# A change to a kernel

A Trainium2 kernel in raw Bass. Each change is traced through the code before it is run; then its result is given, and at the end why.

## The inputs

From the reference program:

~~~python
D_MODEL = 1024
BATCH = 1
SEQ = 128
DEPTH = 2
DEC_BATCH = 1
DEC_SEQ = 512
PAST_LEN = 256
GRID_W = 64
EPS = 1e-6
ROPE_THETA = 10000.0
BLOCK = 128
N_BRANCH = 3
A_HEADS = 8
A_NOPE = 64
A_ROPE = 32
A_QK = A_NOPE + A_ROPE
A_V = 64
Q_LORA = 384
KV_LORA = 256
B_GROUPS = 8
B_WIDTH = 512
B_CHUNK = 128
C_HEADS = 8
C_KV_HEADS = 2
C_GROUP = C_HEADS // C_KV_HEADS
C_HEAD_DIM = 64
WINDOW = 128
P_HEADS = 8
N_KEYS = 128
N_EXPERTS = N_KEYS * N_KEYS
P_QDIM = 256
P_TOPK = 16
TOKEN_BLOCK = 128
IN_SIZES = (Q_LORA, KV_LORA, A_ROPE, 2 * B_WIDTH, C_HEADS * C_HEAD_DIM,
            C_KV_HEADS * C_HEAD_DIM, C_KV_HEADS * C_HEAD_DIM, N_BRANCH * D_MODEL)
IN_DIM = sum(IN_SIZES)
IN_OFFSETS = tuple(sum(IN_SIZES[:i + 1]) for i in range(len(IN_SIZES) - 1))
kernel_name = 'hybrid_diffusion_prefix_trunk_step'
~~~

The reference program's inputs, by name, type and shape:

~~~text
x_prompt: float32 [1, 128, 1024]
x_sample: float32 [1, 512, 1024]
c: float32 [1, 1024]
cache_mla_ckv: float32 [1, 2, 256, 256]
cache_mla_krope: float32 [1, 2, 256, 32]
cache_swa_k: float32 [1, 2, 256, 2, 64]
cache_swa_v: float32 [1, 2, 256, 2, 64]
c_ctx: float32 [1024]
w_mod: float32 [2, 1024, 6144]
b_mod: float32 [2, 6144]
g_attn_norm: float32 [2, 1024]
w_in: float32 [2, 1024, 5536]
g_q_lora: float32 [2, 384]
w_uq: float32 [2, 384, 768]
g_kv_lora: float32 [2, 256]
w_ukv: float32 [2, 256, 1024]
g_qk_a_q: float32 [2, 96]
g_qk_a_k: float32 [2, 96]
w_o_a: float32 [2, 512, 1024]
g_v_b: float32 [2, 512]
w_s_b: float32 [2, 8, 128, 128]
b_s_b: float32 [2, 8, 128]
w_o_b: float32 [2, 512, 1024]
g_qk_c_q: float32 [2, 64]
g_qk_c_k: float32 [2, 64]
sink_c: float32 [2, 8]
w_o_c: float32 [2, 512, 1024]
w_out: float32 [2, 1024, 1024]
g_ffn_norm: float32 [2, 1024]
w_pq: float32 [2, 1024, 2048]
peer_keys: float32 [2, 8, 2, 128, 128]
peer_u: float32 [2, 16384, 1024]
peer_v: float32 [2, 16384, 1024]
~~~

## The kernel

This version passes the check below. Parts that the changes do not touch are left out, as marked.

~~~python
from contextlib import ExitStack
import concourse.bass as bass
from concourse import mybir
ALU = mybir.AluOpType
ACT = mybir.ActivationFunctionType
AX = mybir.AxisListType
F32 = mybir.dt.float32
U32 = mybir.dt.uint32
P = 128
D = 1024
L = 2
NT = 5
NKT = NT + 2
DK = D // P
EPS = 1e-6
H = 8
NOPE, ROPE, AQK = 64, 32, 96
QL, KVL = 384, 256
CD, CKV = 64, 2
TOPK = 16
NEXP = 128 * 128
SLOTS = H * TOPK
NEG = -1e30
LOW = -3.0e38
GAINS = {}
# ... lines 26 to 29 left out
NG = _at
UNIT = 2048
NU = 5
UNITS = ([(("mod", b, k), 2048) for b in range(12) for k in range(2)]
# ... lines 34 to 45 left out
UNO = {}
# ... lines 47 to 50 left out
WTOTAL = _at
# ... lines 52 to 88 left out
STEPS = tensor_steps()
ONE = ("mod", "kv", "cq", "ukv", "u", "uq", "v", "vm", "qc", "kc", "g", "p", "o")
TWO = ("hT", "ckvT", "kaT", "cqT", "kcT", "qT", "s", "PT", "oT", "mT", "pq")
ONES = [s for s in STEPS if s[0] in ONE]
PAIRS = [s for s in STEPS if s[0] in TWO]
ONE_NO = {s: j for j, s in enumerate(ONES)}
PAIR_NO = {s: j for j, s in enumerate(PAIRS)}
NB1, NB2 = 2, 3
LAST_USE = {}
# ... lines 98 to 103 left out
NORMS = ([(("n", 0), NT, D)] + [(("ckv", i), 1, KVL) for i in range(NT)] + [(("cq", i), 1, QL) for i in range(NT)]
# ... lines 105 to 107 left out
NORM_AT = {}
# ... lines 109 to 112 left out
NSTAT = _at
def a_keys(i):
    return [0] if i == 0 else list(range(1, NKT))
def c_keys(i):
    return [0] if i == 0 else [NT, NT + 1] + [t for t in (i - 1, i, i + 1) if 1 <= t < NT]
def unit_keys(u):
    i, r = divmod(u, 2 * H)
    return a_keys(i) if r < H else c_keys(i)
RING = 8
GRP = 4
BODY = 32
TURNS = SLOTS // BODY
NGRP = BODY // GRP
class Signal:
    def __init__(self, sem, layer):
        self.sem, self.layer = sem, layer
    def at(self, l, n):
        return l * self.layer + n
def build(nc, ins, outs):
    with ExitStack() as ctx:
        sb = lambda n, s, d=F32: ctx.enter_context(nc.sbuf_tensor(n, s, d))
        def signal(name, layer):
            return Signal(ctx.enter_context(nc.semaphore(name)), layer)
# ... lines 136 to 138 left out
        big = sb("big", [P, 7168 + 3584])
# ... lines 140 to 153 left out
        base = sb("base", [P, 1])
# ... lines 155 to 158 left out
        scr = lambda a, n: arena[:, S0 + a:S0 + a + n]
# ... lines 160 to 174 left out
        kaT = big[0:AQK, 0:7168].rearrange("p (h t) -> p h t", h=H)
        va = big[:, 7168:].rearrange("p (t n) -> p t n", t=NKT)
        merged = big[:, 0:NT * D].rearrange("p (t n) -> p t n", t=NT)
        g1 = big[:, 5120:7168].rearrange("p (s n) -> p s n", s=2)
        rows = big[:, 0:4096].rearrange("p (s a n) -> p s a n", s=2, a=2)
        grow = big[:, 4096:5120]
        pqT = big[:, 0:16 * NT * P].rearrange("p (q t) -> p q t", q=16)
        kcT = kcv[0:CD, 0:1792].rearrange("p (g t) -> p g t", g=CKV)
        vc = kcv[:, 1792:2688].rearrange("p (t n) -> p t n", t=NKT)
        g2 = kcv[:, 0:2048].rearrange("p (s n) -> p s n", s=2)
        modrow = z[0:2, :, :].rearrange("p t n -> p (t n)")[:, 0:6144]
        zflat = z[:, :, :].rearrange("p t n -> p (t n)")
        h2 = zflat[:, 0:NT * D].rearrange("p (t n) -> p t n", t=NT)
        keys = zflat[:, 5120:7168].rearrange("p (q n) -> p q n", q=16)
        oT = [z[:, i, 0:1536].rearrange("p (k t) -> p k t", k=12) for i in range(NT)]
        ring = [arena[:, r * 2 * D:(r + 1) * 2 * D] for r in range(RING)]
        T0 = RING * 2 * D - S0
        cand = scr(T0, 2048)
        v16 = scr(T0 + 2048, 256)
        i16 = scr(T0 + 2304, 256).bitcast(U32)
        i16f = scr(T0 + 2560, 256)
        tmpk = [zflat[:, 7168 + 256 * r:7168 + 256 * (r + 1)] for r in range(2)]
        cv = zflat[:, 7680:7808]
        ci = zflat[:, 7808:7936].bitcast(U32)
        cab = zflat[:, 7936:8192].bitcast(U32)
        cabf = zflat[:, 8192:8448]
        sel = zflat[:, 8448:8704]
        esum = zflat[:, 8704:8712]
        iota = zflat[:, 8712:8728]
        idx = [scr(T0 + 2816 + 128 * r, 128).bitcast(U32) for r in range(2)]
        gate = [scr(T0 + 3072 + 128 * r, 128) for r in range(2)]
        ihead = scr(T0 + 3328, BODY).bitcast(U32)
        ghead = scr(T0 + 3360, BODY)
        dots = scr(T0 + 3392, BODY)
        gel = scr(T0 + 3424, BODY)
        wts = scr(T0 + 3456, BODY)
        diag = [scr(T0 + 3488 + P * r, P) for r in range(RING)]
        assert T0 + 3488 + RING * P <= 6240
        ps = ctx.enter_context(nc.psum_tensor("ps", [P, 8, 512], F32))
        one = [ps[:, b, :] for b in range(NB1)]
        pair = [ps[:, 2 + 2 * b:4 + 2 * b, :].rearrange("p a n -> p (a n)") for b in range(NB2)]
        acc = [ps[:, 0:2, :].rearrange("p a n -> p (a n)"), pair[2]]
        modd = nc.dram_tensor("mod_rows", [2, 6144], F32, kind="Internal").ap()
        def uses(n, total, b):
            return (total - b + n - 1) // n
# ... lines 220 to 230 left out
        pair_free = [signal(f"pair_free{b}", uses(NB2, len(PAIRS), b)) for b in range(NB2)]
# ... lines 232 to 235 left out
        keys_in = signal("keys_in", 16)
# ... lines 237 to 269 left out
        oT_ready = signal("oT_ready", 2 * NT)
        sg_ready = signal("sg_ready", 6 * NT)
        merge_done = signal("merge_done", 6 * NT)
        mT_ready = signal("mT_ready", NT)
        pq_ready = signal("pq_ready", 16)
        scores_full = signal("scores_full", 2 * NT)
        scores_used = signal("scores_used", 2 * NT)
        cv_ready = signal("cv_ready", NT)
        ce_ready = signal("ce_ready", NT)
        idx_ready = signal("idx_ready", NT)
        head_ready = signal("head_ready", NT * TURNS)
        g_land = [signal(f"g_land{r}", 16 * NT * SLOTS // RING) for r in range(RING)]
        dots_ready = signal("dots_ready", NT * SLOTS // GRP)
        gel_ready = signal("gel_ready", NT * SLOTS // GRP)
        wts_ready = signal("wts_ready", NT * SLOTS // GRP)
        diag_ready = signal("diag_ready", NT * SLOTS)
        slot_used = signal("slot_used", NT * SLOTS + RING)
# ... lines 287 to 289 left out
        waits_passed = signal("waits_passed", 0)
        def alone(eng):
            eng.sem_inc(waits_passed.sem, 1)
        def unit_ap(l, n):
            _, at, size = UNO[n]
            row = ins["weights"][bass.ds(l, 1), at:at + P * size]
            return row.rearrange("a (p n) -> (a p) n", p=P)
        def unit_in(name, k, shape):
            i, _, size = UNO[name]
            return wring[i % NU][:, 0:size].rearrange("p (k n) -> p k n", k=shape)
        def one_of(step):
            return one[ONE_NO[step] % NB1]
        def pair_of(step):
            return pair[PAIR_NO[step] % NB2]
# ... lines 304 to 328 left out
        def _(pool):
            nc.gpsimd.memset(zeros[:], 0.0)
            nc.gpsimd.memset(mhalf[:], -0.5)
            nc.gpsimd.memset(ones[:], 1.0)
            nc.gpsimd.memset(base[:], 0.0).then_inc(const_ready.sem, 1)
            pool.wait_ge(const_ready.sem, 1)
            alone(pool)
            with pool.Fori(0, L) as l:
                for e, (key, cols, width) in enumerate(NORMS):
                    _, at, _, _ = NORM_AT[key]
                    pool.wait_ge(ss_ready.sem, ss_ready.at(l, e + 1))
                    alone(pool)
                    nc.gpsimd.tensor_scalar(ss[:, at:at + cols], ss[:, at:at + cols], 1.0 / width, EPS,
                                            ALU.mult, ALU.add).then_inc(mid_ready.sem, 1)
                    pool.wait_ge(mid_ready.sem, mid_ready.at(l, e + 1))
                    alone(pool)
                    nc.gpsimd.tensor_tensor(rstd[:, at:at + cols], ss[:, at:at + cols],
                                            mhalf[:].to_broadcast([P, cols]), ALU.pow).then_inc(rstd_ready.sem, 1)
                pool.wait_ge(pair_full.sem, pair_full.at(l, len(PAIRS)))
                alone(pool)
                for i in range(NT):
                    with pool.Fori(0, TURNS) as t:
                        pool.wait_ge(head_ready.sem, l * head_ready.layer + t + (i * TURNS + 1))
                        alone(pool)
                        for s in range(BODY):
                            pool.wait_ge(slot_used.sem, l * slot_used.layer + t * BODY + (i * SLOTS + s + 1))
                            alone(pool)
                            pool.indirect_dma_start(
                                out=ring[s % RING], out_offset=None, in_=ins["experts"],
                                in_offset=bass.IndirectOffsetOnAxis(ap=ihead[:, s:s + 1], axis=0)
                            ).then_inc(g_land[s % RING].sem, 16)
                pool.drain().then_inc(layer_end.sem, 1)
                pool.wait_ge(layer_end.sem, layer_end.at(l, 5))
                alone(pool)
        @block.tensor
        def _(pe):
            MM = nc.tensor.matmul
            TR = nc.tensor.transpose
# ... lines 367 to 369 left out
            with pe.Fori(0, L) as l:
                landed = set()
                def unit(name, k):
                    n = UNO[name][0]
                    if name not in landed:
                        landed.add(name)
                        pe.wait_ge(w_land[n % NU].sem, w_land[n % NU].at(l, 16 * (n // NU + 1)))
                    return unit_in(name, 0, k)
                def project(dst, i, name, cols):
                    for k in range(DK):
                        w = unit((name[0], name[1], k // 4), 4)
                        last = MM(dst[:, 0:cols], hT[:, k, i * P:(i + 1) * P], w[:, k % 4, :], start=k == 0, stop=k == DK - 1)
                    return last
                for step in STEPS:
# ... lines 384 to 389 left out
                    elif step in PAIR_NO:
                        j = PAIR_NO[step]
                        if j >= NB2:
                            pe.wait_ge(pair_free[j % NB2].sem, pair_free[j % NB2].at(l, j // NB2))
                        dst = pair_of(step)
                    if kind == "mod":
# ... lines 396 to 525 left out
                    elif kind == "g":
                        t = step[2]
                        if step == ("g", 0, 0):
                            pe.wait_ge(o_moved.sem, o_moved.at(l, 2 * NT))
                        project(dst, t, ("gate", i), 512).then_inc(one_full.sem, 1)
                    elif kind == "p":
                        t, b = step[2], i // 2
# ... lines 533 to 551 left out
                            pe.wait_ge(hT_ready.sem, hT_ready.at(l, 2 * NT))
                        w = unit(("pq", i // 2, 0), 16)
                        for a, b in ((0, 512), (512, NT * P)):
                            for k in range(DK):
                                last = MM(dst[:, a:b], w[:, i % 2 * 8 + k, :], hT[:, k, a:b], start=k == 0, stop=k == DK - 1)
                        last.then_inc(pair_full.sem, 1)
                def key_scores(i):
                    if i == 0:
                        pe.wait_ge(pq_ready.sem, pq_ready.at(l, 16))
                        pe.wait_ge(keys_in.sem, keys_in.at(l, 16))
                        for b in range(NB2):
                            pe.wait_ge(pair_free[b].sem, pair_free[b].at(l, pair_free[b].layer))
                    for half in range(2):
                        if i:
                            pe.wait_ge(scores_used.sem, scores_used.at(l, 2 * (i - 1) + half + 1))
                        for q in range(8):
                            last = MM(pair[half][:, q * P:(q + 1) * P], pqT[:, 8 * half + q, i * P:(i + 1) * P], keys[:, 8 * half + q, :], start=True, stop=True)
                        last.then_inc(scores_full.sem, 1)
                pe.drain().then_inc(slot_used.sem, RING)
                key_scores(0)
                for i in range(NT):
                    if i + 1 < NT:
                        key_scores(i + 1)
                    a = acc[i % 2]
                    if i >= 2:
                        pe.wait_ge(acc_used.sem, acc_used.at(l, i - 1))
                    if i == 0:
                        for b in range(NB1):
                            pe.wait_ge(one_free[b].sem, one_free[b].at(l, one_free[b].layer))
                    for c in range(2):
                        MM(a[:, c * 512:(c + 1) * 512], zeros[:], h2[:, i, c * 512:(c + 1) * 512], start=True, stop=False)
                    with pe.Fori(0, TURNS) as t:
                        for s in range(BODY):
                            pe.wait_ge(diag_ready.sem, l * diag_ready.layer + t * BODY + (i * SLOTS + s + 1))
                            for c in range(2):
                                last = MM(a[:, c * 512:(c + 1) * 512], diag[s % RING], ring[s % RING][:, D + c * 512:D + (c + 1) * 512], start=False, stop=False)
                            last.then_inc(slot_used.sem, 1)
                    for c in range(2):
                        last = MM(a[:, c * 512:(c + 1) * 512], zeros[:], h2[:, i, c * 512:(c + 1) * 512], start=False, stop=True)
# ... lines 591 to 594 left out
        def _(act):
            A = nc.scalar.activation
# ... lines 597 to 602 left out
            with act.Fori(0, L) as l:
# ... lines 604 to 616 left out
                for step in STEPS:
# ... lines 618 to 624 left out
                    if kind == "hT":
                        phase, i = step[1:]
                        act.wait_ge(full.sem, full.at(l, j + 1))
                        A(hT[:, :, i * P:(i + 1) * P], src.rearrange("p (k t) -> p k t", k=DK), ACT.Copy).then_inc(freed.sem, 1)
                        act.drain().then_inc(hT_ready.sem, 1)
                        if step == ("hT", 0, NT - 1):
# ... lines 631 to 677 left out
                    elif kind == "kc":
                        act.wait_ge(full.sem, full.at(l, j + 1))
                        A(kcb[i], src[:, 0:128], ACT.Copy)
                        A(vc[:, i, :], src[:, 128:256], ACT.Copy).then_inc(freed.sem, 1)
                        act.drain().then_inc(kc_in.sem, 1)
                    elif kind == "kcT":
                        act.wait_ge(full.sem, full.at(l, j + 1))
                        A(kcT[:, :, i * P:(i + 1) * P], src[0:CD, 0:256].rearrange("p (g t) -> p g t", g=CKV), ACT.Copy).then_inc(freed.sem, 1)
                        act.drain().then_inc(kcT_ready.sem, 1)
                        if i == 0:
                            act.dma_start(outs["new_swa_k"][0, bass.ds(l, 1)].rearrange("a p g n -> (a p) (g n)"), kcb[0]).then_inc(kv_stored.sem, 16)
                            act.dma_start(outs["new_swa_v"][0, bass.ds(l, 1)].rearrange("a p g n -> (a p) (g n)"), vc[:, 0, :]).then_inc(kv_stored.sem, 16)
                        if i == NT - 1:
                            act.wait_ge(kv_stored.sem, kv_stored.at(l, 32))
                    elif kind == "qT":
                        w = AQK if i % 2 == 0 else CD
                        act.wait_ge(full.sem, full.at(l, j + 1))
                        A(qTb[i % 2][0:w, :], src[0:w, :], ACT.Copy).then_inc(freed.sem, 1)
                        act.drain().then_inc(qT_ready.sem, 1)
                    elif kind == "s":
                        n = len(unit_keys(i)) * P + i % (2 * H) // H
                        act.wait_ge(max_ready.sem, max_ready.at(l, i + 1))
                        if i >= 2:
                            act.wait_ge(pair_full.sem, pair_full.at(l, PAIR_NO[("PT", i - 2)] + 1))
                        A(pb[i % 2][:, 0:n], src[:, 0:n], ACT.Exp, bias=negm[:, i:i + 1], accum_out=rsum[:, i:i + 1]).then_inc(freed.sem, 1)
                        act.drain().then_inc(exp_ready.sem, 1)
                    elif kind == "oT":
                        n = 8 if step[2] == 0 else 4
                        act.wait_ge(full.sem, full.at(l, j + 1))
                        A(oT[i][:, 8 * step[2]:8 * step[2] + n, :], src[:, 0:n * P].rearrange("p (k t) -> p k t", k=n), ACT.Copy).then_inc(freed.sem, 1)
                        act.drain().then_inc(oT_ready.sem, 1)
                        if step == ("oT", NT - 1, 1):
# ... lines 710 to 712 left out
                    elif kind == "g":
                        n = i * NT + step[2]
                        act.wait_ge(full.sem, full.at(l, j + 1))
                        if n >= 2:
                            act.wait_ge(merge_done.sem, merge_done.at(l, n - 1))
                        A(sg[n % 2], src, ACT.Sigmoid).then_inc(freed.sem, 1)
                        act.drain().then_inc(sg_ready.sem, 1)
                    elif kind == "mT":
                        act.wait_ge(full.sem, full.at(l, j + 1))
                        if i >= 2:
                            act.wait_ge(one_full.sem, one_full.at(l, ONE_NO[("o", i - 2, 1)] + 1))
                        A(mT[i % 2], src, ACT.Copy).then_inc(freed.sem, 1)
                        act.drain().then_inc(mT_ready.sem, 1)
                        if i == NT - 1:
                            act.dma_start(grow, row("g_norm")[:, D:2 * D].partition_broadcast(P).rearrange("p a n -> p (a n)")).then_inc(rows_in.sem, 16)
                            for s in range(2):
                                for a, c in ((0, 4), (1, 3)):
                                    act.dma_start(rows[:, s, a, :], modd[s:s + 1, c * D:(c + 1) * D].partition_broadcast(P).rearrange("p a n -> p (a n)")).then_inc(rows_in.sem, 16)
                            act.dma_start(keys, row("keysT").rearrange("a p q n -> (a p) q n")).then_inc(keys_in.sem, 16)
                    elif kind == "pq":
                        act.wait_ge(full.sem, full.at(l, j + 1))
                        A(pqT[:, i, :], src[:, 0:NT * P], ACT.Copy).then_inc(freed.sem, 1)
                        act.drain().then_inc(pq_ready.sem, 1)
                def gate_exp(i):
                    act.wait_ge(cv_ready.sem, cv_ready.at(l, i + 1))
                    A(gate[i % 2], gate[i % 2], ACT.Exp).then_inc(ce_ready.sem, 1)
                gate_exp(0)
                for i in range(NT):
                    if i + 1 < NT:
                        gate_exp(i + 1)
                    with act.Fori(0, TURNS) as t:
                        for g in range(NGRP + 1):
                            n = i * SLOTS // GRP + g
                            if g < NGRP:
                                act.wait_ge(dots_ready.sem, l * dots_ready.layer + t * NGRP + (n + 1))
                                A(gel[:, g * GRP:(g + 1) * GRP], dots[:, g * GRP:(g + 1) * GRP], ACT.Gelu_apprx_tanh).then_inc(gel_ready.sem, 1)
                            if g:
                                act.wait_ge(wts_ready.sem, l * wts_ready.layer + t * NGRP + n)
                                for s in range((g - 1) * GRP, g * GRP):
                                    act.wait_ge(slot_used.sem, l * slot_used.layer + t * BODY + (i * SLOTS + s + 1))
                                    A(diag[s % RING], ident[:], ACT.Copy, scale=wts[:, s:s + 1]).then_inc(diag_ready.sem, 1)
                act.drain().then_inc(layer_end.sem, 1)
                act.wait_ge(layer_end.sem, layer_end.at(l, 5))
        @block.vector
        def _(dve):
            V = nc.vector
            TT, TS, STT = V.tensor_tensor, V.tensor_scalar, V.scalar_tensor_tensor
            dve.wait_ge(cond_ready.sem, 1)
            cflat = cond[:].rearrange("p k s -> p (k s)")
            TT(cflat, cflat, sq[:, 0:2 * DK], ALU.mult).then_inc(cond_ready.sem, 1)
            dve.wait_ge(x_in.sem, 16 * NT)
            dve.wait_ge(const_in.sem, 16 * 3)
            dve.wait_ge(const_ready.sem, 1)
            with dve.Fori(0, L) as l:
                def gain(name, heads):
                    a, n = GAINS[name]
                    return gains[:, a:a + n].unsqueeze(1).to_broadcast([P, heads, n])
                def stat(key):
                    e, at, cols, _ = NORM_AT[key]
                    return e, ss[:, at:at + cols], rstd[:, at:at + cols]
                def squares(key, src, width):
                    e, s, _ = stat(key)
                    V.tensor_tensor_reduce(out=sq[:, 0:width], in0=src, in1=src, scale=1.0, scalar=0.0,
                                           op0=ALU.mult, op1=ALU.add, accum_out=s).then_inc(ss_ready.sem, 1)
                def head_squares(key, src3, heads, n):
                    e, s, _ = stat(key)
                    t = sq[:, 0:heads * n].rearrange("p (h n) -> p h n", h=heads)
                    TT(t, src3, src3, ALU.mult)
                    dve.drain()
                    V.tensor_reduce(s, t, AX.X, ALU.add).then_inc(ss_ready.sem, 1)
                def wait_rstd(key):
                    e, _, r = stat(key)
                    dve.wait_ge(rstd_ready.sem, rstd_ready.at(l, e + 1))
                    return r
                def head_norm(key, src3, heads, n, gname):
                    r = wait_rstd(key)
                    TT(src3, src3, r.unsqueeze(2).to_broadcast([P, heads, n]), ALU.mult)
                    dve.drain()
                    TT(src3, src3, gain(gname, heads), ALU.mult)
                    dve.drain()
                def rotate(src3, heads, half, tile, at):
                    c = rope[:, tile - 1, at:at + half].unsqueeze(1).to_broadcast([P, heads, half])
                    s = rope[:, tile - 1, at + half:at + 2 * half].unsqueeze(1).to_broadcast([P, heads, half])
# ... lines 796 to 920 left out
                for step in STEPS:
# ... lines 922 to 926 left out
                    elif kind == "PT":
# ... lines 928 to 930 left out
                        if i >= 2:
                            dve.wait_ge(o_done.sem, o_done.at(l, i - 1))
                        V.tensor_copy(ptb[i % 2][:, 0:n], pair_of(step)[:, 0:n]).then_inc(pair_free[j % NB2].sem, 1)
                        dve.drain().then_inc(pt_ready.sem, 1)
                    elif kind == "O" and i % H == H - 1:
# ... lines 936 to 942 left out
                        TT(otok[:, 512 * m:512 * (m + 1)].rearrange("p (h n) -> p h n", h=H),
                           one[m].rearrange("p (h n) -> p h n", h=H), r.unsqueeze(2).to_broadcast([P, H, 64]), ALU.mult).then_inc(o_moved.sem, 1)
                    elif kind == "p":
                        bc, t = step[1:]
# ... lines 947 to 952 left out
                        if b == 0:
                            TT(m, one_of(step), sg[n % 2], ALU.mult).then_inc(one_free[j % NB1].sem, 1)
                            dve.drain().then_inc(merge_done.sem, 1)
                        else:
                            TT(sq[:, 0:512], one_of(step), sg[n % 2], ALU.mult).then_inc(one_free[j % NB1].sem, 1)
                            dve.drain()
                            TT(m, m, sq[:, 0:512], ALU.add).then_inc(merge_done.sem, 1)
                            dve.drain()
                    elif kind == "o":
# ... lines 962 to 965 left out
                        dve.wait_ge(one_full.sem, one_full.at(l, j + 1))
                        TT(sq[:, 0:512], one_of(step), g1[:, min(i, 1), c * 512:(c + 1) * 512], ALU.mult).then_inc(one_free[j % NB1].sem, 1)
                        dve.drain()
                        xs = x[:, i, c * 512:(c + 1) * 512]
# ... lines 970 to 974 left out
                for w in (1, 2, 4, 8):
                    TS(iota[:, w:2 * w], iota[:, 0:w], float(w), None, ALU.add)
                    dve.drain()
                def top16(vals, inds, src, tmp):
                    V.max(vals[:, 0:8], src)
                    dve.drain()
                    V.max_index(inds[:, 0:8], vals[:, 0:8], src)
                    V.match_replace(tmp, vals[:, 0:8], src, LOW)
                    dve.drain()
                    V.max(vals[:, 8:16], tmp)
                    dve.drain()
                    V.max_index(inds[:, 8:16], vals[:, 8:16], tmp)
                def choose_experts(i):
                    for half in range(2):
                        dve.wait_ge(scores_full.sem, scores_full.at(l, 2 * i + half + 1))
                        alone(dve)
                        for q in range(8):
                            n = half * 8 + q
                            top16(v16[:, n * 16:(n + 1) * 16], i16[:, n * 16:(n + 1) * 16],
                                  pair[half][:, q * P:(q + 1) * P], tmpk[q % 2][:, 0:P])
                        dve.drain().then_inc(scores_used.sem, 1)
                    vv = v16.rearrange("p (h e k) -> p h e k", h=H, e=2)
                    c4 = cand.rearrange("p (h a b) -> p h a b", h=H, a=16)
                    TT(c4, vv[:, :, 0, :].unsqueeze(3).to_broadcast([P, H, 16, 16]),
                       vv[:, :, 1, :].unsqueeze(2).to_broadcast([P, H, 16, 16]), ALU.add)
                    V.tensor_copy(i16f, i16)
                    dve.drain()
                    for h in range(H):
                        top16(cv[:, h * 16:(h + 1) * 16], ci[:, h * 16:(h + 1) * 16], cand[:, h * 256:(h + 1) * 256], tmpk[h % 2])
                    dve.drain()
                    g3 = gate[i % 2].rearrange("p (h k) -> p h k", h=H)
                    cv3 = cv.rearrange("p (h k) -> p h k", h=H)
                    TT(g3, cv3, cv3[:, :, 0:1].to_broadcast([P, H, 16]), ALU.subtract)
                    TS(cab[:, 0:128], ci, 4, None, ALU.logical_shift_right)
                    TS(cab[:, 128:256], ci, 15, None, ALU.bitwise_and)
                    dve.drain().then_inc(cv_ready.sem, 1)
                    V.tensor_copy(cabf, cab)
                    dve.drain()
                    fi = i16f.rearrange("p (h e k) -> p h e k", h=H, e=2)
                    for e in range(2):
                        pos = cabf[:, e * 128:(e + 1) * 128].rearrange("p (h k) -> p h k", h=H)
                        TT(c4, pos.unsqueeze(3).to_broadcast([P, H, 16, 16]),
                           iota.unsqueeze(1).unsqueeze(1).to_broadcast([P, H, 16, 16]), ALU.is_equal)
                        dve.drain()
                        TT(c4, c4, fi[:, :, e, :].unsqueeze(2).to_broadcast([P, H, 16, 16]), ALU.mult)
                        dve.drain()
                        V.tensor_reduce(sel[:, e * 128:(e + 1) * 128], cand.rearrange("p (n a) -> p n a", a=16), AX.X, ALU.add)
                        dve.drain()
                    STT(sel[:, 0:128], sel[:, 0:128], 128.0, sel[:, 128:256], ALU.mult, ALU.add)
                    dve.drain()
                    TS(idx[i % 2], sel[:, 0:128], base[:], None, ALU.add)
                    dve.wait_ge(ce_ready.sem, ce_ready.at(l, i + 1))
                    V.tensor_reduce(esum, g3, AX.X, ALU.add)
                    dve.drain()
                    V.reciprocal(esum, esum)
                    dve.drain()
                    TT(g3, g3, esum.unsqueeze(2).to_broadcast([P, H, 16]), ALU.mult)
                    dve.drain()
                dve.wait_ge(pq_ready.sem, pq_ready.at(l, 16))
                choose_experts(0)
                for i in range(NT):
                    if i + 1 < NT:
                        choose_experts(i + 1)
                    with dve.Fori(0, TURNS) as t:
                        dve.drain()
                        V.tensor_copy(ihead, idx[i % 2][:, bass.ds(t * BODY, BODY)])
                        V.tensor_copy(ghead, gate[i % 2][:, bass.ds(t * BODY, BODY)])
                        dve.drain().then_inc(head_ready.sem, 1)
                        for g in range(NGRP + 1):
                            n = i * SLOTS // GRP + g
                            if g < NGRP:
                                for s in range(g * GRP, (g + 1) * GRP):
                                    r = s % RING
                                    dve.wait_ge(g_land[r].sem, l * g_land[r].layer + t * (16 * BODY // RING) + 16 * (i * SLOTS // RING + s // RING + 1))
                                    last = V.tensor_tensor_reduce(out=sq[:], in0=ring[r][:, 0:D], in1=h2[:, i, :], scale=1.0, scalar=0.0,
                                                                  op0=ALU.mult, op1=ALU.add, accum_out=dots[:, s:s + 1])
                                    if s % GRP < GRP - 1:
                                        dve.drain()
                                last.then_inc(dots_ready.sem, 1)
                                dve.drain()
                            if g:
                                dve.wait_ge(gel_ready.sem, l * gel_ready.layer + t * NGRP + n)
                                a, b = (g - 1) * GRP, g * GRP
                                TT(wts[:, a:b], gel[:, a:b], ghead[:, a:b], ALU.mult).then_inc(wts_ready.sem, 1)
                    dve.wait_ge(acc_full.sem, acc_full.at(l, i + 1))
                    TT(sq[:], acc[i % 2], g2[:, min(i, 1), :], ALU.mult).then_inc(acc_used.sem, 1)
                    dve.drain()
                    TT(x[:, i, :], x[:, i, :], sq[:], ALU.add)
                    dve.drain()
                TS(base[:], base[:], float(NEXP), None, ALU.add)
                dve.drain().then_inc(layer_end.sem, 1)
# ... lines 1066 to 1099 left out
        for name, (_, at, size) in UNO.items():
# ... lines 1101 to 1120 left out
    pos = np.arange(4 * P)
# ... lines 1122 to 1130 left out
_OUTS = {
# ... lines 1132 to 1134 left out
def kernel(**inputs):
    import concourse.bacc as _bacc
    from concourse.bass_utils import run_bass_kernel_spmd as _run
    nc = _bacc.Bacc("TRN2", target_bir_lowering=False, num_devices=1)
    arrays = lay_out(inputs)
    ins = {n: nc.dram_tensor(f"in_{n}", v.shape, mybir.dt.from_np(v.dtype), kind="ExternalInput").ap() for n, v in arrays.items()}
    outs = {n: nc.dram_tensor(f"out_{n}", s, F32, kind="ExternalOutput").ap() for n, s in _OUTS.items()}
    build(nc, ins, outs)
    r = _run(nc, [{f"in_{n}": v for n, v in arrays.items()}], core_ids=[0])
    return tuple(r.results[0][f"out_{n}"] for n in _OUTS)
~~~

## The check

Each version is built for the chip and then run in the instruction-level simulator with its race detector on. The run must end, and the outputs must be finite and agree with the reference within bounds. A version can fail by a data race, a semaphore race, a deadlock, NaN or inf, wrong values, a read of memory that it has not written, or a refusal by the build. The simulator fills memory that was never written with NaN and refuses most reads of bytes that still belong to an earlier tile.

## Change 1, to the kernel above

~~~diff
--- before.py
+++ after.py
@@ -119,10 +119,12 @@
     i, r = divmod(u, 2 * H)
     return a_keys(i) if r < H else c_keys(i)
 RING = 8
-GRP = 4
+GRP = 2
 BODY = 32
 TURNS = SLOTS // BODY
 NGRP = BODY // GRP
+HALF = BODY // 2
+REFILL = NGRP // 2 + 1
 class Signal:
     def __init__(self, sem, layer):
         self.sem, self.layer = sem, layer
@@ -178,7 +180,7 @@
         g1 = big[:, 5120:7168].rearrange("p (s n) -> p s n", s=2)
         rows = big[:, 0:4096].rearrange("p (s a n) -> p s a n", s=2, a=2)
         grow = big[:, 4096:5120]
-        pqT = big[:, 0:16 * NT * P].rearrange("p (q t) -> p q t", q=16)
+        pqT = big[:, 0:16 * NT * P].rearrange("p (t q n) -> p t q n", t=NT, q=16)
         kcT = kcv[0:CD, 0:1792].rearrange("p (g t) -> p g t", g=CKV)
         vc = kcv[:, 1792:2688].rearrange("p (t n) -> p t n", t=NKT)
         g2 = kcv[:, 0:2048].rearrange("p (s n) -> p s n", s=2)
@@ -189,27 +191,28 @@
         oT = [z[:, i, 0:1536].rearrange("p (k t) -> p k t", k=12) for i in range(NT)]
         ring = [arena[:, r * 2 * D:(r + 1) * 2 * D] for r in range(RING)]
         T0 = RING * 2 * D - S0
-        cand = scr(T0, 2048)
-        v16 = scr(T0 + 2048, 256)
-        i16 = scr(T0 + 2304, 256).bitcast(U32)
-        i16f = scr(T0 + 2560, 256)
-        tmpk = [zflat[:, 7168 + 256 * r:7168 + 256 * (r + 1)] for r in range(2)]
-        cv = zflat[:, 7680:7808]
-        ci = zflat[:, 7808:7936].bitcast(U32)
-        cab = zflat[:, 7936:8192].bitcast(U32)
-        cabf = zflat[:, 8192:8448]
-        sel = zflat[:, 8448:8704]
-        esum = zflat[:, 8704:8712]
-        iota = zflat[:, 8712:8728]
-        idx = [scr(T0 + 2816 + 128 * r, 128).bitcast(U32) for r in range(2)]
-        gate = [scr(T0 + 3072 + 128 * r, 128) for r in range(2)]
-        ihead = scr(T0 + 3328, BODY).bitcast(U32)
-        ghead = scr(T0 + 3360, BODY)
-        dots = scr(T0 + 3392, BODY)
-        gel = scr(T0 + 3424, BODY)
-        wts = scr(T0 + 3456, BODY)
-        diag = [scr(T0 + 3488 + P * r, P) for r in range(RING)]
-        assert T0 + 3488 + RING * P <= 6240
+        cand = scr(T0, 512)
+        sc4 = scr(T0 + 512, 512)
+        v16 = scr(T0 + 1024, 64)
+        i16 = scr(T0 + 1088, 64).bitcast(U32)
+        i16f = scr(T0 + 1152, 64)
+        tmpk = [scr(T0 + 1216 + 256 * r, 256) for r in range(2)]
+        cv = scr(T0 + 1728, BODY)
+        ci = scr(T0 + 1760, BODY).bitcast(U32)
+        cab = scr(T0 + 1792, 2 * BODY).bitcast(U32)
+        cabf = scr(T0 + 1856, 2 * BODY)
+        sel = scr(T0 + 1920, 2 * BODY)
+        esum = scr(T0 + 1984, 2)
+        iota = scr(T0 + 1992, 16)
+        inext = scr(T0 + 2016, BODY).bitcast(U32)
+        gnext = scr(T0 + 2048, BODY)
+        ihead = scr(T0 + 2080, BODY).bitcast(U32)
+        ghead = scr(T0 + 2112, BODY)
+        dots = scr(T0 + 2144, BODY)
+        gel = scr(T0 + 2176, BODY)
+        wts = scr(T0 + 2208, BODY)
+        diag = [scr(T0 + 2240 + P * r, P) for r in range(RING)]
+        assert T0 + 2240 + RING * P <= 6240
         ps = ctx.enter_context(nc.psum_tensor("ps", [P, 8, 512], F32))
         one = [ps[:, b, :] for b in range(NB1)]
         pair = [ps[:, 2 + 2 * b:4 + 2 * b, :].rearrange("p a n -> p (a n)") for b in range(NB2)]
@@ -273,11 +276,10 @@
         mT_ready = signal("mT_ready", NT)
         pq_ready = signal("pq_ready", 16)
         scores_full = signal("scores_full", 2 * NT)
-        scores_used = signal("scores_used", 2 * NT)
-        cv_ready = signal("cv_ready", NT)
-        ce_ready = signal("ce_ready", NT)
-        idx_ready = signal("idx_ready", NT)
-        head_ready = signal("head_ready", NT * TURNS)
+        scores_ready = signal("scores_ready", 2 * NT)
+        cv_ready = signal("cv_ready", NT * TURNS + 1)
+        ce_ready = signal("ce_ready", NT * TURNS + 1)
+        half_ready = signal("half_ready", 2 * NT * TURNS + 1)
         g_land = [signal(f"g_land{r}", 16 * NT * SLOTS // RING) for r in range(RING)]
         dots_ready = signal("dots_ready", NT * SLOTS // GRP)
         gel_ready = signal("gel_ready", NT * SLOTS // GRP)
@@ -348,9 +350,9 @@
                 alone(pool)
                 for i in range(NT):
                     with pool.Fori(0, TURNS) as t:
-                        pool.wait_ge(head_ready.sem, l * head_ready.layer + t + (i * TURNS + 1))
-                        alone(pool)
                         for s in range(BODY):
+                            if s % HALF == 0:
+                                pool.wait_ge(half_ready.sem, l * half_ready.layer + t * 2 + (2 * i * TURNS + s // HALF + 1))
                             pool.wait_ge(slot_used.sem, l * slot_used.layer + t * BODY + (i * SLOTS + s + 1))
                             alone(pool)
                             pool.indirect_dma_start(
@@ -555,23 +557,19 @@
                             for k in range(DK):
                                 last = MM(dst[:, a:b], w[:, i % 2 * 8 + k, :], hT[:, k, a:b], start=k == 0, stop=k == DK - 1)
                         last.then_inc(pair_full.sem, 1)
-                def key_scores(i):
-                    if i == 0:
-                        pe.wait_ge(pq_ready.sem, pq_ready.at(l, 16))
-                        pe.wait_ge(keys_in.sem, keys_in.at(l, 16))
-                        for b in range(NB2):
-                            pe.wait_ge(pair_free[b].sem, pair_free[b].at(l, pair_free[b].layer))
-                    for half in range(2):
-                        if i:
-                            pe.wait_ge(scores_used.sem, scores_used.at(l, 2 * (i - 1) + half + 1))
-                        for q in range(8):
-                            last = MM(pair[half][:, q * P:(q + 1) * P], pqT[:, 8 * half + q, i * P:(i + 1) * P], keys[:, 8 * half + q, :], start=True, stop=True)
-                        last.then_inc(scores_full.sem, 1)
-                pe.drain().then_inc(slot_used.sem, RING)
-                key_scores(0)
-                for i in range(NT):
-                    if i + 1 < NT:
-                        key_scores(i + 1)
+                pe.wait_ge(pq_ready.sem, pq_ready.at(l, 16))
+                pe.wait_ge(keys_in.sem, keys_in.at(l, 16))
+                for b in range(NB2):
+                    pe.wait_ge(pair_free[b].sem, pair_free[b].at(l, pair_free[b].layer))
+                for n in range(2 * NT):
+                    i, half = divmod(n, 2)
+                    if n >= NB2:
+                        pe.wait_ge(scores_ready.sem, scores_ready.at(l, n - NB2 + 1))
+                    for q in range(8):
+                        last = MM(pair[n % NB2][:, q * P:(q + 1) * P], pqT[:, i, 8 * half + q, :], keys[:, 8 * half + q, :], start=True, stop=True)
+                    last.then_inc(scores_full.sem, 1)
+                pe.wait_ge(scores_ready.sem, scores_ready.at(l, 2 * NT))
+                for i in range(NT):
                     a = acc[i % 2]
                     if i >= 2:
                         pe.wait_ge(acc_used.sem, acc_used.at(l, i - 1))
@@ -731,21 +729,25 @@
                             act.dma_start(keys, row("keysT").rearrange("a p q n -> (a p) q n")).then_inc(keys_in.sem, 16)
                     elif kind == "pq":
                         act.wait_ge(full.sem, full.at(l, j + 1))
-                        A(pqT[:, i, :], src[:, 0:NT * P], ACT.Copy).then_inc(freed.sem, 1)
+                        A(pqT[:, :, i, :], src[:, 0:NT * P].rearrange("p (t n) -> p t n", t=NT), ACT.Copy).then_inc(freed.sem, 1)
                         act.drain().then_inc(pq_ready.sem, 1)
-                def gate_exp(i):
-                    act.wait_ge(cv_ready.sem, cv_ready.at(l, i + 1))
-                    A(gate[i % 2], gate[i % 2], ACT.Exp).then_inc(ce_ready.sem, 1)
-                gate_exp(0)
-                for i in range(NT):
-                    if i + 1 < NT:
-                        gate_exp(i + 1)
+                for n in range(2 * NT):
+                    i, half = divmod(n, 2)
+                    act.wait_ge(scores_full.sem, scores_full.at(l, n + 1))
+                    A(pqT[:, i, 8 * half:8 * half + 8, :], pair[n % NB2].rearrange("p (q k) -> p q k", q=8), ACT.Copy)
+                    act.drain().then_inc(scores_ready.sem, 1)
+                act.wait_ge(cv_ready.sem, cv_ready.at(l, 1))
+                A(gnext, gnext, ACT.Exp).then_inc(ce_ready.sem, 1)
+                for i in range(NT):
                     with act.Fori(0, TURNS) as t:
                         for g in range(NGRP + 1):
                             n = i * SLOTS // GRP + g
                             if g < NGRP:
                                 act.wait_ge(dots_ready.sem, l * dots_ready.layer + t * NGRP + (n + 1))
                                 A(gel[:, g * GRP:(g + 1) * GRP], dots[:, g * GRP:(g + 1) * GRP], ACT.Gelu_apprx_tanh).then_inc(gel_ready.sem, 1)
+                            if g == 4:
+                                act.wait_ge(cv_ready.sem, l * cv_ready.layer + t + (i * TURNS + 2))
+                                A(gnext, gnext, ACT.Exp).then_inc(ce_ready.sem, 1)
                             if g:
                                 act.wait_ge(wts_ready.sem, l * wts_ready.layer + t * NGRP + n)
                                 for s in range((g - 1) * GRP, g * GRP):
@@ -984,62 +986,67 @@
                     V.max(vals[:, 8:16], tmp)
                     dve.drain()
                     V.max_index(inds[:, 8:16], vals[:, 8:16], tmp)
-                def choose_experts(i):
-                    for half in range(2):
-                        dve.wait_ge(scores_full.sem, scores_full.at(l, 2 * i + half + 1))
-                        alone(dve)
-                        for q in range(8):
-                            n = half * 8 + q
-                            top16(v16[:, n * 16:(n + 1) * 16], i16[:, n * 16:(n + 1) * 16],
-                                  pair[half][:, q * P:(q + 1) * P], tmpk[q % 2][:, 0:P])
-                        dve.drain().then_inc(scores_used.sem, 1)
-                    vv = v16.rearrange("p (h e k) -> p h e k", h=H, e=2)
-                    c4 = cand.rearrange("p (h a b) -> p h a b", h=H, a=16)
-                    TT(c4, vv[:, :, 0, :].unsqueeze(3).to_broadcast([P, H, 16, 16]),
-                       vv[:, :, 1, :].unsqueeze(2).to_broadcast([P, H, 16, 16]), ALU.add)
+                def choose_keys(turn, part):
+                    if part == 0:
+                        V.tensor_copy(sc4, big[:, bass.ds(turn * 512, 512)])
+                        dve.drain()
+                    for q in range(2 * part, 2 * part + 2):
+                        top16(v16[:, q * 16:(q + 1) * 16], i16[:, q * 16:(q + 1) * 16], sc4[:, q * P:(q + 1) * P], tmpk[q % 2][:, 0:P])
+                    dve.drain()
+                v4 = v16.rearrange("p (h e k) -> p h e k", h=2, e=2)
+                c4 = cand.rearrange("p (h a b) -> p h a b", h=2, a=16)
+                g3 = gnext.rearrange("p (h k) -> p h k", h=2)
+                cv3 = cv.rearrange("p (h k) -> p h k", h=2)
+                wide = [P, 2, 16, 16]
+                def choose_pairs():
+                    TT(c4, v4[:, :, 0, :].unsqueeze(3).to_broadcast(wide), v4[:, :, 1, :].unsqueeze(2).to_broadcast(wide), ALU.add)
                     V.tensor_copy(i16f, i16)
                     dve.drain()
-                    for h in range(H):
-                        top16(cv[:, h * 16:(h + 1) * 16], ci[:, h * 16:(h + 1) * 16], cand[:, h * 256:(h + 1) * 256], tmpk[h % 2])
-                    dve.drain()
-                    g3 = gate[i % 2].rearrange("p (h k) -> p h k", h=H)
-                    cv3 = cv.rearrange("p (h k) -> p h k", h=H)
-                    TT(g3, cv3, cv3[:, :, 0:1].to_broadcast([P, H, 16]), ALU.subtract)
-                    TS(cab[:, 0:128], ci, 4, None, ALU.logical_shift_right)
-                    TS(cab[:, 128:256], ci, 15, None, ALU.bitwise_and)
+                    for h in range(2):
+                        top16(cv[:, h * 16:(h + 1) * 16], ci[:, h * 16:(h + 1) * 16], cand[:, h * 256:(h + 1) * 256], tmpk[h])
+                    dve.drain()
+                    TT(g3, cv3, cv3[:, :, 0:1].to_broadcast([P, 2, 16]), ALU.subtract)
+                    TS(cab[:, 0:BODY], ci, 4, None, ALU.logical_shift_right)
+                    TS(cab[:, BODY:2 * BODY], ci, 15, None, ALU.bitwise_and)
                     dve.drain().then_inc(cv_ready.sem, 1)
                     V.tensor_copy(cabf, cab)
                     dve.drain()
-                    fi = i16f.rearrange("p (h e k) -> p h e k", h=H, e=2)
-                    for e in range(2):
-                        pos = cabf[:, e * 128:(e + 1) * 128].rearrange("p (h k) -> p h k", h=H)
-                        TT(c4, pos.unsqueeze(3).to_broadcast([P, H, 16, 16]),
-                           iota.unsqueeze(1).unsqueeze(1).to_broadcast([P, H, 16, 16]), ALU.is_equal)
-                        dve.drain()
-                        TT(c4, c4, fi[:, :, e, :].unsqueeze(2).to_broadcast([P, H, 16, 16]), ALU.mult)
-                        dve.drain()
-                        V.tensor_reduce(sel[:, e * 128:(e + 1) * 128], cand.rearrange("p (n a) -> p n a", a=16), AX.X, ALU.add)
-                        dve.drain()
-                    STT(sel[:, 0:128], sel[:, 0:128], 128.0, sel[:, 128:256], ALU.mult, ALU.add)
-                    dve.drain()
-                    TS(idx[i % 2], sel[:, 0:128], base[:], None, ALU.add)
-                    dve.wait_ge(ce_ready.sem, ce_ready.at(l, i + 1))
+                def choose_rows(e):
+                    pos = cabf[:, e * BODY:(e + 1) * BODY].rearrange("p (h k) -> p h k", h=2)
+                    fi = i16f.rearrange("p (h e k) -> p h e k", h=2, e=2)
+                    TT(c4, pos.unsqueeze(3).to_broadcast(wide), iota.unsqueeze(1).unsqueeze(1).to_broadcast(wide), ALU.is_equal)
+                    dve.drain()
+                    TT(c4, c4, fi[:, :, e, :].unsqueeze(2).to_broadcast(wide), ALU.mult)
+                    dve.drain()
+                    V.tensor_reduce(sel[:, e * BODY:(e + 1) * BODY], cand.rearrange("p (n a) -> p n a", a=16), AX.X, ALU.add)
+                    dve.drain()
+                def choose_gates(count):
+                    STT(sel[:, 0:BODY], sel[:, 0:BODY], 128.0, sel[:, BODY:2 * BODY], ALU.mult, ALU.add)
+                    dve.wait_ge(ce_ready.sem, count)
                     V.tensor_reduce(esum, g3, AX.X, ALU.add)
                     dve.drain()
+                    TS(inext, sel[:, 0:BODY], base[:], None, ALU.add)
                     V.reciprocal(esum, esum)
                     dve.drain()
-                    TT(g3, g3, esum.unsqueeze(2).to_broadcast([P, H, 16]), ALU.mult)
-                    dve.drain()
-                dve.wait_ge(pq_ready.sem, pq_ready.at(l, 16))
-                choose_experts(0)
-                for i in range(NT):
-                    if i + 1 < NT:
-                        choose_experts(i + 1)
+                    TT(g3, g3, esum.unsqueeze(2).to_broadcast([P, 2, 16]), ALU.mult)
+                    dve.drain()
+                def refill(half):
+                    a, b = half * HALF, (half + 1) * HALF
+                    V.tensor_copy(ihead[:, a:b], inext[:, a:b])
+                    V.tensor_copy(ghead[:, a:b], gnext[:, a:b])
+                    dve.drain().then_inc(half_ready.sem, 1)
+                dve.wait_ge(scores_ready.sem, scores_ready.at(l, 2 * NT))
+                choose_keys(0, 0)
+                choose_keys(0, 1)
+                choose_pairs()
+                choose_rows(0)
+                choose_rows(1)
+                choose_gates(ce_ready.at(l, 1))
+                refill(0)
+                for i in range(NT):
                     with dve.Fori(0, TURNS) as t:
                         dve.drain()
-                        V.tensor_copy(ihead, idx[i % 2][:, bass.ds(t * BODY, BODY)])
-                        V.tensor_copy(ghead, gate[i % 2][:, bass.ds(t * BODY, BODY)])
-                        dve.drain().then_inc(head_ready.sem, 1)
+                        refill(1)
                         for g in range(NGRP + 1):
                             n = i * SLOTS // GRP + g
                             if g < NGRP:
@@ -1056,6 +1063,17 @@
                                 dve.wait_ge(gel_ready.sem, l * gel_ready.layer + t * NGRP + n)
                                 a, b = (g - 1) * GRP, g * GRP
                                 TT(wts[:, a:b], gel[:, a:b], ghead[:, a:b], ALU.mult).then_inc(wts_ready.sem, 1)
+                            if g < 2:
+                                choose_keys(t + (i * TURNS + 1), g)
+                            elif g == 3:
+                                choose_pairs()
+                            elif g in (4, 5):
+                                choose_rows(g - 4)
+                            elif g == 7:
+                                choose_gates(l * ce_ready.layer + t + (i * TURNS + 2))
+                            elif g == REFILL:
+                                dve.drain()
+                                refill(0)
                     dve.wait_ge(acc_full.sem, acc_full.at(l, i + 1))
                     TT(sq[:], acc[i % 2], g2[:, min(i, 1), :], ALU.mult).then_inc(acc_used.sem, 1)
                     dve.drain()
~~~

### Trace

1. The hunks in order.
- Constants: `GRP` 4 to 2, so `NGRP` = 16. New `HALF` = 16 and `REFILL` = 9. `TURNS` stays 4.
- `pqT` becomes `[p, t, q, n]`.
- Scratch: `cand`, `v16`, `cv`, `sel`, `iota` and others shrink or move from `zflat` into `scr`. `sc4`, `inext`, `gnext` are new. `idx` and `gate` go.
- Semaphores: `scores_used`, `idx_ready`, `head_ready` go. `scores_ready` and `half_ready` arrive. `cv_ready` and `ce_ready` have 21 per layer.
- Pool: waits on `half_ready` at s = 0 and 16.
- PE: all ten score groups run first, rotating over `pair[n % 3]`. The `key_scores` function, its calls and the line between them leave.
- ACT: the pq copy gets a new layout, scores are copied over `pqT`, and the exp is per turn.
- DVE: expert choice is cut into per-turn pieces, with `refill(half)` and interleaved calls at g = 0, 1, 3, 4, 5, 7, 9.

2. Scratch space and bounds. The last diag ends at T0 + 2240 + 1024 = T0 + 3264, below the previous T0 + 4512, and the assert still covers it. Chained offsets: `tmpk` 1216..1728, `cv` to 1760, `ci` to 1792, `cab` to 1856, `cabf` to 1920, `sel` to 1984, `esum` to 1986, `iota` 1992..2008, `inext` 2016..2048, `gnext` to 2080. None overlaps.

3. Does the score copy overwrite queries still needed? Group n reads `pqT[:, i, 8 * half + q, :]`, and ACT overwrites exactly that block after `scores_full.at(l, n + 1)`. Group 1 reads q 8..15 and copy 0 writes q 0..7. Flat columns are i*2048 + half*1024, the ones group n alone consumes. The increment sits on the last matmul, and matmuls complete in program order, so this closes.

4. PSUM reuse. Group 3 uses `pair[0]` after `scores_ready` 1, meaning copy 0 is drained. Group 9 waits for 7, the copy of group 6, also `pair[0]`. Group 0 waits for all `pair_free`. Before accumulation, `scores_ready.at(l, 2 * NT)` clears `pair[2]`, which is `acc[1]`. Closed.

5. Does a turn's score slice match its heads? Turn k reads `big[:, 512*k : 512*k+512]`, four q blocks, two heads with e = 0, 1. Tile i, turn t is 4i + t, at i*2048 + t*512. The last turn prefetches turn 20: 10240..10752, exactly the end of `big` (10752). It is the last tile of `va`, beyond the 10240 columns of `pqT`. The result is never gathered: the final `refill(0)` precedes the next layer's initial one. In bounds.

6. Counts. `half_ready`: 1 initially, then `refill(1)` and `refill(0)` in each of 20 turns, total 41 = 2*20 + 1. Pool turn 0 waits for 1 and 2, turn 1 for 3 and 4, turn 19 for 39 and 40. `cv_ready`: 1 + 20 = 21, with ACT waiting for 1, then 2..21. `ce_ready` is the same. `scores_ready` is 10. All agree.

7. Overwrites of the heads. `refill(0)` at g = 9 replaces `ihead[0:16]`. DVE has by then waited for `g_land` of slots 0..15 (g = 0..7), so those gathers are complete. `ghead[0:16]` was last read by the weight product at g = 8. `refill(1)` comes after all 32 landings of the previous turn, and reads `inext[16:32]` before the next `choose_gates` at g = 7. `gnext` is rewritten at g = 3, later than that. Closed.

8. Does the exp exchange cycle? ACT at g = 4 waits for the `cv_ready` that DVE posts at g = 3. DVE waits for `ce_ready` at g = 7, after posting dots 4. ACT needs weights through its earlier groups, and those are posted. No cycle here.

9. Credits for the ring. Pool's first gather has `pool.wait_ge(slot_used.sem, l * slot_used.layer + t * BODY + (i * SLOTS + s + 1))`: at l = 0, i = 0, t = 0, s = 0 it needs 1. Before the change, `pe.drain().then_inc(slot_used.sem, RING)` gave 8 up front. That line is in the removed PE block, between `key_scores` and `key_scores(0)`. The thirteen added PE lines are four waits and a loop over the free pairs, the scores and the next `for i`; none increments `slot_used`.

10. Does anything else supply it? The declared total is `NT * SLOTS + RING` = 640 + 8. The matmul line `last.then_inc(slot_used.sem, 1)` supplies 640, and the removed drain supplied the other 8. So in the passing version the omitted lines had no further share in that total, and the diff adds none. The remaining increment needs `diag_ready` 1.

11. Following it through. ACT makes the first diag only after `act.wait_ge(slot_used.sem, ...)`, which also needs 1, and after `wts_ready`. The weights need gelu, the dots, and `g_land[0]` at 16, which only Pool's first gather posts. Pool needs `slot_used` 1. PE stands at `diag_ready` 1. DVE passes the initial choice, `refill(0)`, `refill(1)`, then stops at `g_land[0]`. ACT stops at `dots_ready` 1. All four stand still, with `slot_used` at 0.

12. Remaining placement question. `iota` is now in arena scratch, and its doubling loop stands before DVE's wait on `scores_ready`. Could PE or ACT still use those bytes in the pq phase? The arena tenants are in omitted lines, and the `iota` seed is too. DVE has passed the `o` steps, which retires the `mT` readers, but the location of `hT` is not visible. Not decided by printed lines.

13. Operands. The `refill` copies, the five-way `pqT` copy view (three dims beyond nothing unusual: p, t, n) and `sc4` are SBUF operands on DVE and ACT. The score copy reads PSUM on ACT, which the Trainium skill's PSUM page permits. Nothing is refused.

14. Weighing. The score exchange, refill and exp handshakes close. The lost initial credit of `RING` closes a cycle through Pool, DVE, ACT and PE on every schedule, in layer 0 at the first gather. The `iota` placement is only a possibility. The forecast is that the simulation stops with the engines waiting on each other.

Verdict before the run: it deadlocks (chance of passing: 2 in 100).

### Result

The version deadlocked.

~~~text
DeadlockException: Deadlock detected!
simulate(): machine quiescent with 16 timeline(s) still parked — deadlock:
  Core 0: PL waits for PE, PE waits for ACT, ACT waits for DVE, DVE waits for PL.
  The program has branches, so an instruction said to be still to come may never run.
  Core 0: PL is stuck at I-979 (EventSemaphore, just before kernel.py:358): slot_used (Sem179) is 0 and must be >= 1. PE I-6372 (Matmult, kernel.py:585) would add 1, but comes 1 instruction after I-6371, where PE is stuck; 159 more instructions would add to it.
  Core 0: PE is stuck at I-6371 (Matmult, kernel.py:585): diag_ready (Sem178) is 0 and must be >= 1. ACT I-8965 (Activation, kernel.py:755) would add 1, but comes 4 instructions after I-8950, where ACT is stuck; 159 more instructions would add to it.
  Core 0: ACT is stuck at I-8950 (Activation, kernel.py:747): dots_ready (Sem175) is 0 and must be >= 1. DVE I-14062 (ISA, kernel.py:1056) would add 1, but comes 4 instructions after 
~~~

## Trying a fix

Step 9 found this fault. Its missing `RING` credit is the message's `slot_used` at 0 at I-979; PE I-6371 and ACT I-8950 stand as in step 11. The message is cut after DVE I-14062. A repair can supply 8 increments after the PE steps.

~~~diff
--- before.py
+++ after.py
@@ -558,4 +558,5 @@
                                 last = MM(dst[:, a:b], w[:, i % 2 * 8 + k, :], hT[:, k, a:b], start=k == 0, stop=k == DK - 1)
                         last.then_inc(pair_full.sem, 1)
+                pe.drain().then_inc(slot_used.sem, RING)
                 pe.wait_ge(pq_ready.sem, pq_ready.at(l, 16))
                 pe.wait_ge(keys_in.sem, keys_in.at(l, 16))
~~~

Pool's first eight gathers get their credits, and each layer again adds 640 + 8 = 648, its declared total. The drain stands after all PE steps, as in the passing version, so PE's reads in those steps precede the gathers. Turn handshakes and bounds recount cleanly. The remaining risk is a fault hidden by the stop: the new scratch addresses, above all `iota`, may meet an unprinted tenant. A pass is likely. Chance of passing: 80 in 100.

The patched version passed the check.

The patched version passes, which confirms that the missing credit caused the stall and that the simulator found no fault hidden behind it. It cures the fault: the drain again stands after the PE steps and ahead of the `pq_ready` wait, and the turn-wise expert choice stays. The message in fact breaks off after "comes 4 instructions after", within the ACT line that names I-14062. The pass settles nothing about a chip.

## Why change 1 failed

The deciding rule comes from the code and the message: a ring whose free count is posted by its consumer, and whose producer waits for a count of 1 already before its first slot, needs its first credits from elsewhere. Before the change, the drain between the body of `key_scores` and its first call gave them. A chip would hang too; the Trainium skill's page on debugging hangs names an unsatisfiable set of semaphore waits as a cause. The chip was not run.

The trace in hindsight. The forecast of a deadlock was right. Step 9 decided it by listing the removed PE block's increment, step 10 by balancing 648 against 640, and step 11 by following the stall to the same four engines that the message names. One count in step 9 is wrong: the thirteen added PE lines hold five waits, not four, since `scores_ready` is waited for twice, once inside the loop over the scores and once after it. None of them increments `slot_used`, so the step's conclusion stands.

The counts hold when recounted: `half_ready` 41, `cv_ready` and `ce_ready` 21, `scores_ready` 10, and the turn 20 prefetch 10240..10752.

Step 12 rested on left-out lines about the arena's tenants and the `iota` seed. The patched version keeps that placement and passes, so the simulator found no race there. Its pass also agrees with the closures of steps 3, 4, 7 and 8. Whether that placement is free of races on a chip was not tested.

To carry over. When a rewrite deletes a helper around a ring's prologue, list each increment that stood between the deleted function and its first call, and balance the ring semaphore's declared per-layer total against the increments that remain.
